# A change to a kernel

A Trainium2 kernel in raw Bass. Each change is traced through the code before it is run; then its result is given, and at the end why.

## The inputs

From the reference program:

~~~python
D_MODEL = 1024
BATCH = 1
SEQ = 256
DEPTH = 4
CHUNK = 64
QBLOCK = 128
ROPE_THETA = 10000.0
NORM_EPS = 1e-6
N_MIXERS = 3
A_HEADS = 8
A_QK_DIM = 64
A_V_DIM = 2 * A_QK_DIM
A_WIDTH = A_HEADS * A_V_DIM
A_QK_WIDTH = A_HEADS * 2 * A_QK_DIM
A_IN = 2 * A_QK_WIDTH + A_WIDTH + A_WIDTH
B_WIDTH = D_MODEL
B_CONV = 31
B_IN = 3 * B_WIDTH
C_HEADS = 8
C_NOPE = 128
C_ROPE = 64
C_QK = C_NOPE + C_ROPE
C_V = 128
C_Q_LORA = 256
C_KV_LORA = 128
C_WIDTH = C_HEADS * C_V
C_IN = C_Q_LORA + C_KV_LORA + C_ROPE + C_WIDTH
N_A = (DEPTH + 2) // 3
N_B = (DEPTH + 1) // 3
N_C = DEPTH // 3
DEPTH_2 = 2
N_EVEN = (DEPTH_2 + 1) // 2
N_ODD = DEPTH_2 // 2
N_Q_HEADS = 8
N_KV_HEADS = 2
HEAD_DIM = 64
Q_GROUP = N_Q_HEADS // N_KV_HEADS
WINDOW = 128
ATTN_BLOCK = 128
ALIBI_MAX = 8.0
CONV_WIDTH_B = D_MODEL // 2
CONV_GROUPS_B = 8
CONV_K_B = 3
Q_DIM = N_Q_HEADS * HEAD_DIM
KV_DIM = N_KV_HEADS * HEAD_DIM
EVEN_IN = Q_DIM + 2 * KV_DIM + 3 * CONV_WIDTH_B
EVEN_MIX = Q_DIM + CONV_WIDTH_B
def setup_inputs(seed=0):
    out = dict(first_inputs(seed))
    for name, value in second_inputs(seed + 1).items():
        if name != "x":
            out[name + "_2"] = value
    return out
def setup_inputs(seed=0):
    import zlib
    import numpy as np
    out = dict(_drawn_inputs(seed))
    spreads = {}
    factors = {'a_norm_g': 3.728,
     'a_q_norm_g': 4.632,
     'a_k_norm_g': 5.767,
     'a_sub_norm_g': 5.764,
     'b_norm_g': 5.924,
     'b_b_in': 8.0,
     'b_conv_b': 8.0,
     'b_ln_g': 8.0,
     'b_ln_b': 8.0,
     'c_norm_g': 5.523,
     'c_cq_norm_g': 8.0,
     'c_ckv_norm_g': 8.0,
     'c_q_norm_g': 8.0,
     'c_k_norm_g': 7.915,
     'norm_mix_2': 3.826,
     'norm_ffn_2': 21.504,
     'hy_q_gain_2': 64.0,
     'hy_k_gain_2': 64.0,
     'hy_sinks_2': 43.152,
     'rg_conv_b_2': 30.162,
     'rg_gate_a_b_2': 64.0,
     'rg_gate_x_b_2': 64.0}
    for name, (base, spread) in spreads.items():
        noise = np.random.default_rng([zlib.crc32(name.encode()), seed]).standard_normal(out[name].shape)
        drawn = base * np.exp(spread * noise) if base else spread * noise
        out[name] = __import__('jax').numpy.asarray(drawn.astype(out[name].dtype))
    for name, factor in factors.items():
        out[name] = (out[name] * factor).astype(out[name].dtype)
    return out
~~~

## The kernel

This version passes the check below. Parts that the changes do not touch are left out, as marked.

~~~python
from contextlib import ExitStack
import numpy as np
import concourse.bass as bass
from concourse import mybir
ALU = mybir.AluOpType
ACT = mybir.ActivationFunctionType
F32 = mybir.dt.float32
F32R = mybir.dt.float32r
I32 = mybir.dt.int32
U32 = mybir.dt.uint32
AX = mybir.AxisListType.X
P = 128
SEQ = 256
TILES = SEQ // P
D = 1024
# ... lines 16 to 18 left out
A_HEADS, A_QK, A_V = 8, 64, 128
A_LAMBDA_INIT = (0.8 - 0.6 * float(np.exp(-0.3 * 0)), 0.8 - 0.6 * float(np.exp(-0.3 * 3)))
CHUNK = 64
CONV_TAPS = 31
C_HEADS, C_NOPE, C_ROPE, C_V = 8, 128, 64, 128
# ... lines 24 to 26 left out
H_HEADS, H_KV_HEADS, H_DIM = 8, 2, 64
# ... lines 28 to 33 left out
D_FF = 3584
FF_STEP = 512
FF_STEPS = D_FF // FF_STEP
N_EXPERTS = 8
GRANULE = 2048
RAW = 6
SPLIT = 3
ITEMS = 16
# ... lines 42 to 72 left out
def constants(inputs):
    half = A_QK // 2
# ... lines 75 to 81 left out
    parts = {
# ... lines 83 to 93 left out
    at, col = {}, 0
    for name, a in parts.items():
        at[name] = (col, a.shape[1])
        col += a.shape[1]
    return np.ascontiguousarray(np.concatenate(list(parts.values()), axis=1).astype(np.float32)), at
class Banks:
    SHORT, LONG = 0, 4
    def __init__(self):
        self.turns = {0: 0, 4: 0}
        self.at = {}
# ... lines 104 to 106 left out
    def plan(self, name, ring=0, parts=False):
        n = self.turns[ring]
        self.turns[ring] += 1
        self.at[name] = (ring + n % 4, n // 4)
        self.order[name] = len(self.order)
        if parts:
            self.in_parts[name] = len(self.in_parts)
    def again(self, name, before):
        bank, use = self.at[before]
        self.at[name] = (bank, use + 1)
class Steps:
    def __init__(self, eng, sem):
        self.eng, self.sem, self.done = eng, sem, 0
    def link(self, instruction):
        self.done = self.done + 1
        instruction.then_inc(self.sem, 1)
        self.eng.wait_ge(self.sem, self.done)
A_FIRST = (0, 1, 2, 3, 6, 7)
A_BESIDE = (4, 5)
A_UNITS = A_FIRST + A_BESIDE
def a_order():
    order = []
    for n, u in enumerate(A_FIRST):
        order += [("product", 2 * u), ("product", 2 * u + 1)]
        before = A_FIRST[n - 1]
# ... lines 132 to 158 left out
    kind, u, half, t = piece
# ... lines 160 to 240 left out
    first, last = [("gates", h) for h in range(4)], [("gates", h) for h in range(4, R_HEADS)]
# ... lines 242 to 255 left out
    at = order.index(("down", FF_STEPS - 2, 1))
    return order[:at] + early + order[at:]
def moe_order():
    last = FF_STEPS - 1
    order = []
    for j in range(FF_STEPS + 1):
        if j < FF_STEPS:
            order += [("gate", j)]
        if 1 <= j <= last:
# ... lines 265 to 273 stand in the diff
        if j == last:
            order += [("down first", last - 1), ("turn", last), ("down second", last - 1)]
        elif j >= 1:
# ... lines 277 to 283 stand in the diff
MOE_SHORT = sum(kind != "index" and kind not in DOWN for kind, _ in moe_order())
assert MOE_SHORT % 4 == 0
def plan_banks():
    banks = Banks()
# ... lines 288 to 291 left out
        for kind, i in a_attention_order():
# ... lines 293 to 305 left out
        for kind, i in h_order() + h_attention_order():
# ... lines 307 to 327 left out
        for kind, i in c_order() + c_attention_order():
# ... lines 329 to 349 left out
        for kind, i in order:
# ... lines 351 to 355 left out
    for kind, i in b_order():
# ... lines 357 to 368 left out
    for kind, j, t in ffn_order():
# ... lines 370 to 373 left out
    for kind, i in r_order():
# ... lines 375 to 384 left out
    for i in range(2):
        banks.plan(("moe", "first", i), parts=True)
    for kind, j in moe_order():
# ... lines 388 to 400 stand in the diff
        self.number = 0
def packed(a):
    c, n = a.shape[0] // P, a.shape[1]
    return a.reshape(c, P, n).transpose(1, 0, 2).reshape(P, c * n)
def plan_granules(w, banks):
    granules, first = [], {}
# ... lines 407 to 418 left out
        last = (layer, kind, 2 * u + 1) if half == 1 else halves
        granules.append(Granule(rows(a, 4 * half, 4 * half + 4, col, 512), (4, 512), last, banks.ticks[(layer, kind, u, half)] - 1))
    def in_pieces(a, layer, kind, u):
        for half in range(2):
            in_piece(a, layer, kind, u, half, 512 * u)
    def whole(a, col, n, last, plain=False):
# ... lines 425 to 428 left out
    for layer in ("a0", "b", "c", "a1", "h", "ffn", "r"):
        first[layer] = len(granules)
# ... lines 431 to 471 left out
        if layer == "ffn":
            for kind, j, t in ffn_order():
                if kind in ("gate", "up") and t == 0:
                    halved(w[f"ffn_w_{kind}_2"][0], FF_STEP * j, FF_STEP, [(layer, kind, j, 0), (layer, kind, j, 1)])
                if kind == "down":
# ... lines 477 to 481 left out
                    else:
                        halves += 1
                        before = ("up", j + 1, 1) if j + half < FF_STEPS - 1 else ("turn", FF_STEPS - 1, 1)
# ... lines 485 to 501 left out
    for before, granule in zip(granules, granules[1:]):
# ... lines 503 to 507 left out
        self.high, self.low = high, low
    def __getitem__(self, index):
        return Parts(self.high[index], self.low[index])
    def rearrange(self, pattern, **sizes):
        return Parts(self.high.rearrange(pattern, **sizes), self.low.rearrange(pattern, **sizes))
class Buffers:
    pass
class Core:
    def __init__(self, nc, ctx, w, consts, const_at, out, banks, plan):
        self.nc, self.w, self.consts, self.out = nc, w, consts, out
        self.banks = banks
# ... lines 519 to 521 left out
        def sb(name, shape, dtype=F32):
            return ctx.enter_context(nc.sbuf_tensor(name, shape, dtype))
        def sem(name):
            return ctx.enter_context(nc.semaphore(name))
        self.psum = ctx.enter_context(nc.psum_tensor("psum", [P, 8, 512], F32))
        self.raw = sb("raw", [P, RAW, GRANULE])
        self.high = sb("high", [P, SPLIT, GRANULE], F32R)
        self.low = sb("low", [P, SPLIT, GRANULE], F32R)
        self.x = sb("x", [P, TILES, D])
        self.h = sb("h", [P, TILES, D])
        self.hT = Parts(sb("hT_high", [P, KC, SEQ], F32R), sb("hT_low", [P, KC, SEQ], F32R))
        self.yT = Parts(sb("yT_high", [P, KC, SEQ], F32R), sb("yT_low", [P, KC, SEQ], F32R))
# ... lines 534 to 542 stand in the diff
        self.best = sb("best", [P, TILES, 8], U32)
        self.carved = 0
# ... lines 545 to 547 left out
        self.ident, self.before, self.ones, self.mean = const("ident"), const("before"), const("ones"), const("mean")
        self.cos = const("cos").rearrange("p (t d) -> p t d", t=TILES)
        self.sin = const("sin").rearrange("p (t d) -> p t d", t=TILES)
        self.back, self.count, self.neghalf = const("back"), const("count"), const("neghalf")
        self.vecs = const("vecs").rearrange("p (c r) -> p c r", c=KC)
        self.first_const = const_at["cos"][0]
        at = 0
        def small(n):
            nonlocal at
            at += n
            return self.small[:, at - n:at]
# ... lines 559 to 564 left out
        self.out_eps = small(2 * GROUP)
        self.decay, self.negdecay = small(KC), small(KC)
        self.soft = [small(KC) for _ in range(6)]
# ... lines 568 to 574 stand in the diff
        self.sink_exp = small(4)
        self.out_ms, self.out_rstd = small(2 * GROUP), small(2 * GROUP)
        self.logits = small(TILES * 8)
        self.sorted = small(TILES * 8)
        self.first = small(TILES * 2)
        self.gap, self.both = small(TILES), small(TILES)
        self.share = small(TILES * 2)
        self.chosen = small(TILES * N_EXPERTS).rearrange("p (t e) -> p t e", t=TILES)
        self.weight = small(TILES * N_EXPERTS).rearrange("p (t e) -> p t e", t=TILES)
# ... lines 584 to 590 stand in the diff
        self.spread_landed = sem("spread_landed")
        self.lambdas_landed = sem("lambdas_landed")
# ... lines 593 to 602 left out
        self.part_ready = sem("part_ready")
# ... lines 604 to 610 left out
        self.ms_ready = sem("ms_ready")
        self.rstd_ready = sem("rstd_ready")
        self.h_ready = sem("h_ready")
        self.tile_squares = sem("tile_squares")
        self.rows_stored = sem("rows_stored")
        self.index_filled = sem("index_filled")
        self.gathered = sem("gathered")
        self.half_squares = sem("half_squares")
        self.tile_rstd = sem("tile_rstd")
        self.tile_scaled = sem("tile_scaled")
        self.added = set()
# ... lines 622 to 660 left out
        self.r_mixed = sem("r_mixed")
        self.r_gated = sem("r_gated")
# ... lines 663 to 668 stand in the diff
        self.late_keys_ready = sem("late_keys_ready")
    def reset_arena(self):
# ... lines 671 to 681 left out
    def bank(self, name):
        return self.psum[:, self.banks.at[name][0], :]
    def take(self, pe, name, more=0):
        b, use = self.banks.at[name]
        if use > 0:
            pe.wait_ge(self.freed[b], use + more)
    def fill(self, matmul, name):
        matmul.then_inc(self.filled[self.banks.at[name][0]], 1)
    def wait_filled(self, eng, name, more=0):
        b, use = self.banks.at[name]
        eng.wait_ge(self.filled[b], use + 1 + more)
    def release(self, instruction, name):
        instruction.then_inc(self.freed[self.banks.at[name][0]], 1)
    def wait_released(self, eng, name, more=0):
        b, use = self.banks.at[name]
        eng.wait_ge(self.freed[b], use + 1 + more)
    def wait_part(self, eng, name, more=0):
        eng.wait_ge(self.part_ready, self.banks.in_parts[name] + 1 + more)
# ... lines 700 to 706 left out
    def column(self, name, c, row=0):
# ... lines 708 to 719 left out
def sync_weights(k, sp):
    for t in range(TILES):
        sp.dma_start(k.x[:, t, :], k.w["x"][0].rearrange("(t p) d -> p t d", p=P)[:, t, :]).then_inc(k.x_landed[t], 16)
    sp.dma_start(k.const[:, 0:k.first_const], k.consts[:, 0:k.first_const]).then_inc(k.const_landed, 16)
    for g, granule in enumerate(k.granules):
        if g == 1:
            sp.dma_start(k.const[:, k.first_const:], k.consts[:, k.first_const:]).then_inc(k.rest_landed, 16)
            sp.dma_start(k.spread[:, :], k.w["spread"][:, 0:N_SPREAD].broadcast_to([P, N_SPREAD])).then_inc(k.spread_landed, 16)
        if g == 4:
            last_loads(k, sp)
        if g >= RAW:
            before = k.granules[g - RAW]
            if before.plain:
                k.wait_used(sp, before.last)
            else:
                sp.wait_ge(k.low_ready, before.number + 1)
        c, n = granule.shape
        sp.dma_start(k.raw[:, g % RAW, 0:c * n], k.w["weights"][g][:, 0:c * n]).then_inc(k.landed[g % RAW], 16)
def ahead(k, eng, name, limit=None):
    engine = "act" if eng is k.nc.scalar else "dve"
    step = name if isinstance(name, int) else k.banks.order[name]
    while k.split_so_far[engine] < len(k.granules):
        g = k.split_so_far[engine]
        granule = k.granules[g]
        if not granule.plain:
# ... lines 745 to 749 left out
            if engine == "act":
                if n >= SPLIT:
                    k.wait_used(eng, split_granules(k)[n - SPLIT].last)
# ... lines 753 to 763 left out
    high, low, raw = k.high[:, slot, 0:n], k.low[:, slot, 0:n], k.raw[:, raw_slot, 0:n]
# ... lines 765 to 774 left out
        high, low, raw = (a[:, g, n * c:n * (c + 1)] for a in (k.high, k.low, k.raw))
# ... lines 776 to 786 left out
def granule_parts(k, g, c):
    n, slot = k.granules[g].shape[1], k.granules[g].number % SPLIT
    parts = Parts(k.high[:, slot, 0:c * n], k.low[:, slot, 0:c * n])
    return parts.rearrange("p (c n) -> p c n", c=c)
def three_passes(pe, out, lhs, rhs, start, stop):
    pe.matmul(out, lhs.high, rhs.high, start=start, stop=False)
    pe.matmul(out, lhs.high, rhs.low, start=False, stop=False)
    return pe.matmul(out, lhs.low, rhs.high, start=False, stop=stop)
LAMBDAS_AT = 6144
def last_loads(k, sp):
# ... lines 797 to 799 left out
    sp.dma_start(k.router[:, :, :], k.w["moe_router_2"][0].rearrange("(c p) e -> p c e", p=P)).then_inc(k.router_landed, 16)
def rope_tables(k, v, steps, tables, gain, tile_tables=True):
    half = A_QK // 2
# ... lines 803 to 808 left out
    steps = k.engine_steps["dve"]
# ... lines 810 to 843 left out
def high_parts(k, act, n, parts):
    gain = NORM_GAIN[n]
    for i in parts:
        name = ("norm", n, i)
        k.wait_filled(act, name)
        for c in (2 * i, 2 * i + 1):
            last = act.activation(k.hT.high[:, c, :], k.bank(name)[:, SEQ * (c % 2):SEQ * (c % 2 + 1)], ACT.Copy,
                                  scale=k.column(gain[0], c, gain[1]))
# ... lines 852 to 861 left out
def half_squares(k, act, layer, half):
    for t in range(TILES):
        k.wait_released(act, (layer, "out", 2 * half + t))
        place = 2 * half + t
        last = act.activation(k.h[:, t, 512 * half:512 * (half + 1)], k.x[:, t, 512 * half:512 * (half + 1)], ACT.Square,
                              scale=float(D) ** -0.5, accum_out=k.half_ms[:, place:place + 1])
# ... lines 868 to 887 left out
def last_rows_squares(k, v, half):
    cols = slice(512 * half, 512 * (half + 1))
# ... lines 890 to 895 left out
        if k.banks.order[name] not in k.added:
# ... lines 897 to 902 left out
def tiled_scalar(k, act, n, x_from):
    at, layer = tiled_at(n), x_from[0][0]
# ... lines 905 to 914 left out
    for half in range(2):
        cols = slice(512 * half, 512 * (half + 1))
# ... lines 917 to 926 left out
    at, steps = tiled_at(n), k.engine_steps["pool"]
# ... lines 928 to 936 left out
    at = tiled_at(n)
# ... lines 938 to 1037 left out
        steps = k.engine_steps["pool"]
# ... lines 1039 to 1067 left out
def wait_normed(k, pe, parts):
    n, done = k.normed
# ... lines 1070 to 1072 left out
def products(k, pe, names, g, lhs, kc, n, first=0, halves=2, ready=None, turn=None):
    for half in range(halves):
# ... lines 1075 to 1107 left out
    for half in range(2):
# ... lines 1109 to 1113 left out
def out_tensor(k, pe, layer, ready=None):
    g = k.first_granule[NEXT_LAYER[layer]] - 4
    for n in range(2):
        products(k, pe, [(layer, "out", 2 * n), (layer, "out", 2 * n + 1)], g + 2 * n, k.yT, KC, 512, ready=ready if n == 0 else None,
                 turn=RAW_NORM.get(layer) if n == 1 else None)
# ... lines 1119 to 1138 left out
ATTENTIONS = {"a0": 0, "c": 1, "a1": 2, "h": 3}
WEIGHTED = {"a0": 0, "a1": 1}
SCORE_SCALE = {"c": C_QK ** -0.5, "h": H_DIM ** -0.5}
# ... lines 1142 to 1157 left out
    b.gate = k.carve(TILES, A_HEADS * A_V)
# ... lines 1159 to 1168 left out
    first = 8 * (2 * (head // 4) + t) + 2 * (head % 4) + m
    return k.q_root[:, first:first + n]
STAGED = {"a0": (8, 0), "c": (12, 12), "a1": (16 + 8, 16), "h": (28, 28)}
GROUP_MS = {"a0": 0, "c": 8, "a1": 26, "h": 34}
Q_EPS = A_QK * EPS
def a_piece(k, pe, layer, piece):
    kind, u, half, t = piece
# ... lines 1176 to 1186 left out
        at = 4 * half + c
        last = three_passes(pe, k.bank(name), lhs[:, at, P * t:P * (t + 1)], w[:, c, :], at == 0, at == KC - 1)
# ... lines 1189 to 1196 left out
    for kind, i in a_order():
# ... lines 1198 to 1215 left out
    base = ITEMS * ATTENTIONS[layer]
# ... lines 1217 to 1261 left out
    for kind, i in a_order():
        name = (layer, kind, i)
        bank = k.bank(name)
# ... lines 1265 to 1297 left out
    scale = token_scale(k, act, 3 if layer == "a1" else 0, t)
# ... lines 1299 to 1305 left out
    base = ITEMS * ATTENTIONS[layer]
# ... lines 1307 to 1349 left out
    steps = k.engine_steps["dve"]
    probs, weights, turned = attention_buffers(k)
    base = ITEMS * ATTENTIONS[layer]
# ... lines 1353 to 1413 left out
    steps = k.engine_steps["dve"]
# ... lines 1415 to 1450 left out
    half = A_QK // 2
# ... lines 1452 to 1463 left out
    half = A_QK // 2
# ... lines 1465 to 1482 left out
    steps = k.engine_steps["pool"]
# ... lines 1484 to 1486 left out
        cols = slice(8 * (i % 4), 8 * (i % 4 + 1))
# ... lines 1488 to 1495 left out
        cols = slice(GROUP * (g % 2), GROUP * (g % 2 + 1))
# ... lines 1497 to 1507 left out
    b.gate = k.carve(KC, SEQ)
# ... lines 1509 to 1523 left out
        for half in range(2):
# ... lines 1525 to 1530 left out
    for kind, i in b_order():
# ... lines 1532 to 1564 left out
    for i, (kind, pair) in enumerate(B_PRODUCTS):
# ... lines 1566 to 1572 left out
        for half in range(2):
# ... lines 1574 to 1603 left out
    steps = k.engine_steps["dve"]
# ... lines 1605 to 1611 left out
        for half in range(2):
# ... lines 1613 to 1636 left out
        for half in range(2):
# ... lines 1638 to 1688 left out
    b.gate = k.carve(TILES, C_WIDTH)
# ... lines 1690 to 1705 left out
    kind, u, half, t = piece
# ... lines 1707 to 1720 left out
        at = 4 * half + c
        last = three_passes(pe, k.bank(name), lhs[:, at, P * t:P * (t + 1)], w[:, c, :], at == 0, at == KC - 1)
# ... lines 1723 to 1729 left out
    for kind, i in c_order():
# ... lines 1731 to 1734 left out
        bank = k.bank(name)
# ... lines 1736 to 1812 left out
    for kind, i in c_order():
# ... lines 1814 to 1823 left out
        bank = k.bank(name)
# ... lines 1825 to 1836 left out
        if kind in ("q", "kv"):
# ... lines 1838 to 1877 left out
    base = ITEMS * ATTENTIONS["c"]
# ... lines 1879 to 1905 left out
    steps = k.engine_steps["dve"]
# ... lines 1907 to 1910 left out
    base = GROUP_MS["c"]
    turns = [(kind, i) for kind, i in c_order() if kind in ("low", "q", "kv")]
    def roots(n, m):
        first = 8 * ((base + n) % 4)
        return k.group_rstd[:, first:first + m]
    def reduce(n):
        kind, i = turns[n]
# ... lines 1918 to 1920 left out
        last = v.tensor_reduce(k.group_ms[:, col:col + 2], squares[:, 0:2 * C_NOPE].rearrange("p (h n) -> p h n", h=2), AX, ALU.add)
# ... lines 1922 to 1928 left out
        bank, low, root = k.bank(name), b.low[:, i, :], roots(n, 3)
# ... lines 1930 to 1939 left out
        bank, tile = k.bank(name), slice(P * i, P * (i + 1))
# ... lines 1941 to 1950 left out
        half = C_ROPE // 2
# ... lines 1952 to 1992 left out
    steps = k.engine_steps["dve"]
    base, scale = ITEMS * ATTENTIONS["c"], SCORE_SCALE["c"]
# ... lines 1995 to 2041 left out
    half = C_ROPE // 2
# ... lines 2043 to 2051 left out
    for kind, i in c_order():
        if kind in ("low", "q", "kv"):
# ... lines 2054 to 2088 left out
        last = three_passes(pe, out, w[:, c, P * half:P * (half + 1)], k.hT[:, c, :], c == 0, c == KC - 1)
    if half == 1:
        k.fill(last, name)
def h_piece(k, pe, piece, turn=False):
    u, half, t = piece
# ... lines 2094 to 2104 left out
        last = three_passes(pe, k.bank(name), k.yT[:, 4 * half + c, P * t:P * (t + 1)], w[:, c, :], half == 1 and c == 0, half == 0 and c == 3)
# ... lines 2106 to 2114 left out
    for kind, i in h_order():
        name = ("h", kind, i)
        if kind in ("q", "kv"):
# ... lines 2118 to 2180 left out
    for kind, i in h_order():
# ... lines 2182 to 2186 left out
        bank = k.bank(name)
# ... lines 2188 to 2190 left out
        if kind in ("q", "kv"):
# ... lines 2192 to 2204 left out
    base = ITEMS * ATTENTIONS["h"]
# ... lines 2206 to 2237 left out
def h_vector(k, v):
    b = h_buffers(k)
    steps = k.engine_steps["dve"]
# ... lines 2241 to 2246 left out
        kind, i = turns[n]
# ... lines 2248 to 2272 left out
    def convolve(i):
# ... lines 2274 to 2279 left out
        for tap in range(H_TAPS):
            for c in (2 * i, 2 * i + 1):
                window, weight = b.padded[:, c, tap:tap + SEQ], k.column("hy_conv_w_2", c, tap)
# ... lines 2283 to 2306 left out
    base, scale = ITEMS * ATTENTIONS["h"], SCORE_SCALE["h"]
# ... lines 2308 to 2376 left out
def ffn_tensor(k, pe):
    b = ffn_buffers(k)
    g = k.first_granule["ffn"]
    for kind, j, t in ffn_order():
# ... lines 2381 to 2390 left out
        if kind == "down":
# ... lines 2392 to 2397 left out
            def down(g, half, n, t, first, final):
# ... lines 2399 to 2559 left out
def r_vector(k, v):
# ... lines 2561 to 2568 left out
    def conv(pair):
        ahead(k, v, ("r", "x", pair))
        k.wait_released(v, ("r", "x", pair))
        for tap in range(R_TAPS):
            for c in (2 * pair, 2 * pair + 1):
                window, weight = b.padded[:, c, tap:tap + SEQ], k.column("rg_conv_w_2", c, tap)
# ... lines 2575 to 2606 left out
    def mixed(pairs):
        v.wait_ge(steps.sem, steps.done)
# ... lines 2609 to 2635 left out
SLOTS = P
# ... lines 2637 to 2652 left out
def short_turns(t):
    return (MOE_SHORT // 4) * t
def more_rounds(k, eng, one_round):
    eng.wait_ge(k.work_ready, 1)
# ... lines 2657 to 2663 left out
def table_entry(k, eng, i):
    at = k.work[0:1, i:i + 1] if isinstance(i, int) else k.work[0:1, bass.ds(i, 1)]
    return eng.value_load(at, min_val=0, max_val=N_EXPERTS - 1)
# ... lines 2667 to 2684 left out
def round_number(k, i, t):
    before = k.granules[-1]
    return before.number + 1 + i + ROUND * t
def load_round(k, sp, t, expert):
    for i, (kind, j, half, _, _) in enumerate(ROUND_GRANULES):
        slot = (k.first_granule["moe"] + i) % RAW
        sp.wait_ge(k.low_ready, round_number(k, i - RAW, t) + 1)
        src = k.w["moe_weights"][bass.ds(expert, 1), i].rearrange("e p n -> (e p) n")
        sp.dma_start(k.raw[:, slot, :], src).then_inc(k.landed[slot], 16)
def split_one(k, eng, i, t):
    first = k.first_granule["moe"]
    if eng is k.nc.scalar:
        eng.wait_ge(k.landed[(first + i) % RAW], 16 * ((first + i) // RAW + 1) + 16 * (ROUND // RAW) * t)
    split(k, eng, round_number(k, i, 0) % SPLIT, (first + i) % RAW, GRANULE, round_number(k, i, t))
def wait_round_used(k, eng, i, t):
# ... lines 2700 to 2702 left out
    else:
        k.wait_filled(eng, ("moe",) + last, short_turns(t) if last[0] != "expert" else t)
# ... lines 2705 to 2707 left out
def split_round(k, eng, done, index, t):
    while done < ROUND and ROUND_GRANULES[done - SPLIT][4] < index:
        if eng is k.nc.scalar:
            wait_round_used(k, eng, done - SPLIT, t)
# ... lines 2712 to 2714 left out
def split_next(k, eng, i, t):
    if eng is k.nc.scalar:
        wait_round_used(k, eng, ROUND - SPLIT + i, t)
    split_one(k, eng, i, t + 1)
# ... lines 2719 to 2722 left out
def moe_pool(k, pool):
    b = moe_buffers(k)
    rows = k.w["rows"]
# ... lines 2726 to 2736 stand in the diff
    k.take(pe, "logits")
    for half in range(2):
# ... lines 2739 to 2759 left out
    k.fill(pe.matmul(bank[:, 0:8], k.ones, chosen1, start=False, stop=True), "totals")
    pe.wait_ge(k.h_ready, 2 * (len(NORM_GAIN) - len(UNSCALED) - len(TILED)))
# ... lines 2762 to 2775 stand in the diff
def scatter_tensor(k, pe, b, i, t):
    half, tile = i // 2, i % 2
    name = ("moe", "scatter", i)
# ... lines 2779 to 2785 stand in the diff
def gather_tensor(k, pe, b, name, i, more):
    k.take(pe, name, more)
    for c in range(4 * i, 4 * i + 4):
        for tile in range(TILES):
            last = pe.matmul(k.bank(name)[:, P * (c % 4):P * (c % 4 + 1)], k.h[:, tile, P * c:P * (c + 1)],
                             b.placed[:, tile, :], start=(tile == 0), stop=(tile == TILES - 1))
    k.fill(last, name)
def gather_scalar(k, act, b, name, i, more):
    k.wait_filled(act, name, more)
    for c in range(4 * i, 4 * i + 4):
        last = act.activation(b.tokens.high[:, c, :], k.bank(name)[:, P * (c % 4):P * (c % 4 + 1)], ACT.Copy,
                              scale=k.column("norm_ffn_2", c, 1))
    last.then_inc(k.part_ready, 1)
def gather_vector(k, v, b, name, i, more, more_parts):
    k.wait_filled(v, name, more)
    k.wait_part(v, name, more_parts)
    for c in range(4 * i, 4 * i + 4):
        last = v.scalar_tensor_tensor(b.tokens.low[:, c, :], k.bank(name)[:, P * (c % 4):P * (c % 4 + 1)],
                                      k.column("norm_ffn_2", c, 1), b.tokens.high[:, c, :].bitcast(F32), ALU.mult, ALU.subtract)
    k.release(last, name)
def turn_rows(k, pe, b, name, i, more):
    k.take(pe, name, more)
# ... lines 2808 to 2814 stand in the diff
    for kind, i in moe_order():
        name = ("moe", kind, i)
        if kind in ("gate", "up"):
            for half in range(2):
                pe.wait_ge(k.low_ready, round_number(k, i_granule, t) + 1)
                if kind == "gate" and i == 0:
                    if first:
                        k.wait_released(pe, ("moe", "first", half))
                    else:
                        k.wait_released(pe, ("moe", "gather", half), short_turns(t - 1))
# ... lines 2825 to 2830 left out
                if half == 0:
# ... lines 2832 to 2842 stand in the diff
            k.fill(last, name)
        if kind == "turn":
            k.wait_released(pe, ("moe", "up", i), more)
            k.take(pe, name, more)
            for c in range(4):
                last = pe.transpose(k.bank(name)[:, P * c:P * (c + 1)], b.hidden[:, i % 2, P * c:P * (c + 1)], k.ident)
# ... lines 2849 to 2866 stand in the diff
                start, stop = i == 0 and half == 0, i == FF_STEPS - 1 and half == 1
# ... lines 2868 to 2882 left out
def round_parts(k, i, c):
    slot = round_number(k, i, 0) % SPLIT
    parts = Parts(k.high[:, slot, :], k.low[:, slot, :])
    return parts.rearrange("p (c n) -> p c n", c=c)
def moe_scalar(k, act):
    b = moe_buffers(k)
    split_first(k, act)
    act.wait_ge(k.gap_ready, 1)
# ... lines 2891 to 2902 stand in the diff
                    k.wait_released(act, ("moe", "up", i - 2), more)
                k.wait_filled(act, name, more)
                k.release(act.activation(b.silu[:, i % 2, :], k.bank(name), ACT.Silu), name)
# ... lines 2906 to 2921 stand in the diff
        one_round(t, True)
    one_round(N_EXPERTS - 1, False)
# ... lines 2924 to 2929 stand in the diff
    b = moe_buffers(k)
# ... lines 2931 to 2933 left out
    k.wait_filled(v, "token logits")
    k.release(v.tensor_copy(k.logits, k.bank("token logits")[:, 0:TILES * 8]), "token logits")
    k.wait_released(v, "token logits")
# ... lines 2937 to 2941 left out
    v.wait_ge(steps.sem, steps.done)
# ... lines 2943 to 2945 left out
    v.wait_ge(steps.sem, steps.done)
# ... lines 2947 to 2960 left out
    def put(expert, second):
        for tile in range(TILES):
            column = k.place[:, second, tile, expert:expert + 1] if isinstance(expert, int) else \
                k.place[:, second, tile, bass.ds(expert, 1)]
            v.tensor_scalar(b.placed[:, tile, :], k.count, 1.0, column, ALU.add, ALU.is_equal).then_inc(k.placed, 1)
# ... lines 2966 to 2978 left out
    steps.link(v.tensor_tensor(k.weight, k.one_hot[:, :, 0, :], k.one_hot[:, :, 1, :], ALU.add))
    over, upto, match = k.over[:, 0:8], k.over[:, 8:16], k.over[:, 16:24]
    listed = k.over[:, 24:24 + N_WORK]
# ... lines 2982 to 2991 stand in the diff
        steps.link(v.tensor_copy(listed[:, 0:1], upto[:, 7:8]))
        for r in range(N_EXPERTS):
            steps.link(v.scalar_tensor_tensor(match, upto, float(r + 1), over, ALU.is_equal, ALU.mult))
            steps.link(v.tensor_tensor_reduce(match, match, k.count[:, 0:8], 1.0, 0.0, ALU.mult, ALU.add, listed[:, r + 1:r + 2]))
        v.tensor_copy(k.work[:, 0:N_WORK], listed).then_inc(k.work_ready, 1)
# ... lines 2997 to 3061 stand in the diff
LAYERS = ("a0", "b", "c", "a1", "h", "ffn", "r", "moe")
def build(nc, w, consts, const_at, out, banks, plan, layers=LAYERS):
# ... lines 3064 to 3117 left out
def store(k, sp, layers):
    rows = k.out[0].rearrange("(t p) d -> p t d", p=P)
    if layers[-1] == "moe":
        for i in range(4):
            moe_wait_scatter(k, sp, i)
            half, tile = i // 2, i % 2
            cols = slice(512 * half, 512 * (half + 1))
            sp.dma_start(rows[:, tile, cols], k.x[:, tile, cols]).then_inc(k.stored, 16)
        sp.wait_ge(k.stored, 64)
        return
    for name in out_names(layers[-1]):
        k.wait_released(sp, name)
    sp.dma_start(rows, k.x[:, :, :]).then_inc(k.stored, 16)
    sp.wait_ge(k.stored, 16)
INPUTS = ("x", "moe_router_2")
WEIGHTS = ("a_w_in", "a_w_out", "b_w_in", "b_w_out", "c_w_in", "c_w_uq", "c_w_ukv", "c_w_out", "hy_w_in_2", "hy_w_out_2",
# ... lines 3134 to 3150 left out
def kernel(**inputs):
# ... lines 3152 to 3160 left out
    plan = plan_granules({name: np.asarray(inputs[name]) for name in WEIGHTS}, banks)
# ... lines 3162 to 3166 left out
    arrays["in_spread"] = spread_row(inputs)
    w["spread"] = nc.dram_tensor("in_spread", arrays["in_spread"].shape, F32, kind="ExternalInput").ap()
# ... lines 3169 to 3174 stand in the diff
    results = run_bass_kernel_spmd(nc, [arrays], core_ids=[0])
    return results.results[0]["out_x"]
~~~

## The check

Each version is built for the chip and then run in the instruction-level simulator with its race detector on. The run must end, and the outputs must be finite and agree with the reference within bounds. A version can fail by a data race, a semaphore race, a deadlock, NaN or inf, wrong values, a read of memory that it has not written, or a refusal by the build. The simulator fills memory that was never written with NaN and refuses most reads of bytes that still belong to an earlier tile.

## Change 1, to the kernel above

~~~diff
--- before.py
+++ after.py
@@ -265,9 +265,9 @@
             order += [("turn", j - 1)]
         if j < FF_STEPS:
             order += [("up", j)]
-        if j == 0:
+        if j == 1:
             order += [("unplace", 0)]
-        if j == 1:
+        if j == 2:
             order += [("index", 0)]
         if j == FF_STEPS:
             order += [("gather", 0), ("gather", 1)]
@@ -277,7 +277,6 @@
             order += [("down", j - 1)]
     return order
 DOWN = {"down": (0, 1), "down first": (0,), "down second": (1,)}
-HELD = (("down first", FF_STEPS - 2), ("turn", FF_STEPS - 1))
 RAW_NORM = {"b": 2, "c": 3, "h": 5, "r": 7}
 RAW_NORMS = tuple(RAW_NORM.values())
 UNSCALED = (0, 2, 3, 5)
@@ -388,13 +387,13 @@
         if kind != "index" and kind not in DOWN:
             banks.plan(("moe", kind, j), parts=kind in ("gather", "turn"))
     for half in range(2):
-        banks.plan(("moe", "expert", half), Banks.LONG, parts=True)
+        banks.plan(("moe", "expert", half), Banks.LONG)
     for i in range(2):
         banks.plan(("moe", "scatter", i), Banks.LONG)
     for i in range(2):
         banks.again(("moe", "scatter", 2 + i), ("moe", "scatter", i))
     return banks
-MOE_PARTS = 4 + FF_STEPS
+MOE_PARTS = 2 + FF_STEPS
 class Granule:
     def __init__(self, src, shape, last, step, plain=False):
         self.src, self.shape, self.last, self.step, self.plain = src, shape, last, step, plain
@@ -534,9 +533,10 @@
         self.const = sb("const", [P, consts.shape[1]])
         self.spread = sb("spread", [P, N_SPREAD])
         self.arena = sb("arena", [P, ARENA])
-        self.small = sb("small", [P, 672])
+        self.small = sb("small", [P, 704])
         self.work = sb("work", [P, 16], I32)
         self.index = sb("index", [P, 1], mybir.dt.uint32)
+        self.row_index = sb("row_index", [P, 1], mybir.dt.uint32)
         self.router = sb("router", [P, KC, N_EXPERTS])
         self.router_parts = Parts(sb("router_high", [P, KC, N_EXPERTS], F32R), sb("router_low", [P, KC, N_EXPERTS], F32R))
         self.late_keys = sb("late_keys", [P, 2 * P], F32R)
@@ -568,7 +568,9 @@
         self.group_ms, self.group_rstd = small(4 * 8), small(4 * 8)
         self.top, self.lowest, self.sums, self.inverse = small(4), small(4), small(4), small(4)
         self.ratio = small(2)
-        self.token_id = small(2)
+        self.token = small(3 * TILES).rearrange("p (t c) -> p t c", t=TILES)
+        self.spare_row, self.minus_spare_row = small(3), small(1)
+        self.row_weight = small(1)
         self.b_eps = small(1)
         self.c_sums = small(ITEMS)
         self.h_sums, self.h_sink_exps, self.h_neg_sinks = small(ITEMS), small(ITEMS), small(H_HEADS)
@@ -584,7 +586,7 @@
         self.place = small(2 * TILES * N_EXPERTS).rearrange("p (s t e) -> p s t e", s=2, t=TILES)
         self.over = small(5 * 8)
         self.one_hot = small(2 * TILES * N_EXPERTS).rearrange("p (t k e) -> p t k e", t=TILES, k=2)
-        assert at <= 672
+        assert at <= 704
         self.x_landed = [sem(f"x_landed_{t}") for t in range(TILES)]
         self.const_landed = sem("const_landed")
         self.rest_landed = sem("rest_landed")
@@ -663,6 +665,13 @@
         self.r_high_ready = sem("r_high_ready")
         self.routed = sem("routed")
         self.placed = sem("placed")
+        self.tokens_ready = sem("tokens_ready")
+        self.pairs_filled = sem("pairs_filled")
+        self.rows_known = sem("rows_known")
+        self.base_stored = sem("base_stored")
+        self.scattered = sem("scattered")
+        self.x_back = sem("x_back")
+        self.last_high = sem("last_high")
         self.gap_ready = sem("gap_ready")
         self.share_ready = sem("share_ready")
         self.work_ready = sem("work_ready")
@@ -2726,11 +2735,23 @@
     pool.wait_ge(k.h_ready, 2 * (len(NORM_GAIN) - len(UNSCALED) - len(TILED)))
     pool.dma_start(rows.rearrange("(t p) d -> p t d", p=P), k.h[:, :, :]).then_inc(k.rows_stored, 16)
     pool.wait_ge(k.rows_stored, 16)
+    base = k.w["base"]
+    pool.dma_start(base[0:SEQ, :].rearrange("(t p) d -> p t d", p=P), k.x[:, :, :]).then_inc(k.base_stored, 16)
+    pool.dma_start(base[SEQ:SEQ + SLOTS, :], k.x[:, 0, :]).then_inc(k.base_stored, 16)
+    pool.wait_ge(k.base_stored, 32)
     for t in range(N_EXPERTS - 1):
         k.wait_released(pool, ("moe", "unplace", 0), short_turns(t))
         pool.indirect_dma_start(b.rows, None, rows, bass.IndirectOffsetOnAxis(ap=k.index[:, 0:1], axis=0)).then_inc(k.gathered, 16)
+        for half in range(2):
+            k.wait_released(pool, ("moe", "expert", half), t)
+        pool.indirect_dma_start(base, bass.IndirectOffsetOnAxis(ap=k.row_index[:, 0:1], axis=0), k.x[:, 0, :], None,
+                                compute_op=ALU.add).then_inc(k.scattered, 16)
+    pool.wait_ge(k.scattered, 16 * (N_EXPERTS - 1))
+    pool.dma_start(k.x[:, :, :], base[0:SEQ, :].rearrange("(t p) d -> p t d", p=P)).then_inc(k.x_back, 16)
+def late_turns(t):
+    return 2 * (t - (N_EXPERTS - 1))
 def moe_wait_scatter(k, sp, i):
-    k.wait_released(sp, ("moe", "scatter", i), (k.more + (N_EXPERTS - 1)) * 2)
+    k.wait_released(sp, ("moe", "scatter", i), k.more * 2)
 def moe_tensor(k, pe):
     b = moe_buffers(k)
     pe.wait_ge(k.router_low_ready, 1)
@@ -2762,14 +2783,17 @@
     pe.wait_ge(k.placed, 2)
     for i in range(2):
         gather_tensor(k, pe, b, ("moe", "first", i), i, 0)
-    moe_round_tensor(k, pe, b, 0, None, True)
+    moe_round_tensor(k, pe, b, 0, True)
     with pe.Fori(1, N_EXPERTS - 1) as t:
-        moe_round_tensor(k, pe, b, t, t - 1, True)
-    moe_round_tensor(k, pe, b, N_EXPERTS - 1, N_EXPERTS - 2, False)
+        moe_round_tensor(k, pe, b, t, True)
+    moe_round_tensor(k, pe, b, N_EXPERTS - 1, False)
     for i in range(4):
         scatter_tensor(k, pe, b, i, N_EXPERTS - 1)
     def whole_round(t, _):
-        moe_round_tensor(k, pe, b, t, None, False)
+        pe.wait_ge(k.placed, 2 * t + 2)
+        for i in range(2):
+            gather_tensor(k, pe, b, ("moe", "gather", i), i, short_turns(t - 1))
+        moe_round_tensor(k, pe, b, t, False)
         for i in range(4):
             scatter_tensor(k, pe, b, i, t)
     more_rounds(k, pe, whole_round)
@@ -2779,7 +2803,7 @@
     if i == 0:
         k.wait_released(pe, ("moe", "unplace", 0), short_turns(t))
     k.wait_released(pe, ("moe", "expert", half), t)
-    k.take(pe, name, 2 * t)
+    k.take(pe, name, late_turns(t))
     cols = slice(512 * half, 512 * (half + 1))
     pe.matmul(k.bank(name), b.unplaced[:, tile, :], b.out.high[:, cols], start=True, stop=False)
     k.fill(pe.matmul(k.bank(name), b.unplaced[:, tile, :], b.out.low[:, cols], start=False, stop=True), name)
@@ -2808,7 +2832,7 @@
     for c in range(4 * i, 4 * i + 4):
         last = pe.transpose(k.bank(name)[:, P * (c % 4):P * (c % 4 + 1)], b.rows[:, P * c:P * (c + 1)], k.ident)
     k.fill(last, name)
-def moe_round_tensor(k, pe, b, t, before, by_rows):
+def moe_round_tensor(k, pe, b, t, by_rows):
     more = short_turns(t)
     first = isinstance(t, int) and t == 0
     i_granule = 0
@@ -2832,11 +2856,14 @@
                     last.then_inc(k.half_done, 1)
                 i_granule += 1
             k.fill(last, name)
-            if i == 0 and before is not None:
-                half = 0 if kind == "gate" else 1
-                for tile in range(TILES):
-                    scatter_tensor(k, pe, b, 2 * half + tile, before)
-        if kind == "unplace":
+        if kind == "unplace" and by_rows:
+            pe.wait_ge(k.tokens_ready, t + 1)
+            k.take(pe, name, more)
+            out = k.bank(name)[:, 2 * P:2 * P + 3]
+            for tile in range(TILES):
+                pe.matmul(out, b.placed[:, tile, :], k.token[:, tile, :], start=(tile == 0), stop=False)
+            pe.matmul(out, k.ident, k.spare_row, start=False, stop=True).then_inc(k.pairs_filled, 1)
+        if kind == "unplace" and not by_rows:
             k.take(pe, name, more)
             for tile in range(TILES):
                 last = pe.transpose(k.bank(name)[:, P * tile:P * (tile + 1)], b.placed[:, tile, :], k.ident)
@@ -2849,18 +2876,14 @@
             k.fill(last, name)
         if kind == "index" and by_rows:
             pe.wait_ge(k.placed, 2 * t + 4)
-            out = k.bank(("moe", "unplace", 0))[:, 2 * P:2 * P + 1]
+            out = k.bank(("moe", "unplace", 0))[:, 2 * P + 4:2 * P + 5]
             for tile in range(TILES):
-                last = pe.matmul(out, b.placed[:, tile, :], k.token_id[:, tile:tile + 1], start=(tile == 0), stop=(tile == TILES - 1))
-            last.then_inc(k.index_filled, 1)
+                last = pe.matmul(out, b.placed[:, tile, :], k.token[:, tile, 0:1], start=(tile == 0), stop=(tile == TILES - 1))
+            k.fill(last, ("moe", "unplace", 0))
         if kind == "gather" and by_rows:
             if i == 0:
                 pe.wait_ge(k.gathered, 16 * t + 16)
             turn_rows(k, pe, b, name, i, more)
-        if kind == "gather" and not by_rows:
-            if i == 0:
-                pe.wait_ge(k.placed, 2 * t + 4)
-            gather_tensor(k, pe, b, name, i, more)
         if kind in DOWN:
             k.wait_released(pe, ("moe", "turn", i), more)
             for half in DOWN[kind]:
@@ -2891,12 +2914,12 @@
     act.activation(k.both, k.gap, ACT.Exp).then_inc(k.share_ready, 1)
     for i in range(2):
         gather_scalar(k, act, b, ("moe", "first", i), i, 0)
-    def one_round(t, pipelined):
+    def one_round(t, by_rows):
         more = short_turns(t)
         done = SPLIT
         for index, (kind, i) in enumerate(moe_order()):
             name = ("moe", kind, i)
-            if (kind, i) not in HELD:
+            if (kind, i) != ("turn", FF_STEPS - 1):
                 done = split_round(k, act, done, index, t)
             if kind == "gate":
                 if i >= 2:
@@ -2906,16 +2929,25 @@
             if kind == "turn":
                 k.wait_filled(act, name, more)
                 act.activation(b.hiddenT.high[:, i % 2, :], k.bank(name), ACT.Copy).then_inc(k.part_ready, 1)
-            if kind == "gather":
+            if kind == "gather" and by_rows:
                 gather_scalar(k, act, b, name, i, more)
-        if pipelined:
+        if by_rows:
             split_next(k, act, 0, t)
             split_next(k, act, 1, t)
+            act.wait_ge(k.rows_known, t + 1)
+            if isinstance(t, int):
+                act.wait_ge(k.base_stored, 32)
+            else:
+                act.wait_ge(k.scattered, 16 * t)
         for half in range(2):
             name = ("moe", "expert", half)
+            cols = slice(512 * half, 512 * (half + 1))
             k.wait_filled(act, name, t)
-            act.activation(b.out.high[:, 512 * half:512 * (half + 1)], k.bank(name), ACT.Copy).then_inc(k.part_ready, 1)
-        if pipelined:
+            if by_rows:
+                k.release(act.activation(k.x[:, 0, cols], k.bank(name), ACT.Copy, scale=k.row_weight), name)
+            else:
+                act.activation(b.out.high[:, cols], k.bank(name), ACT.Copy).then_inc(k.last_high, 1)
+        if by_rows:
             split_next(k, act, 2, t)
     one_round(0, True)
     with act.Fori(1, N_EXPERTS - 1) as t:
@@ -2924,6 +2956,8 @@
     def whole_round(t, _):
         for i in range(SPLIT):
             split_one(k, act, i, t)
+        for i in range(2):
+            gather_scalar(k, act, b, ("moe", "gather", i), i, short_turns(t - 1))
         one_round(t, False)
     more_rounds(k, act, whole_round)
 def moe_vector(k, v):
@@ -2982,10 +3016,16 @@
     k.wait_filled(v, "totals")
     k.release(v.tensor_scalar(over, k.bank("totals")[:, 0:8], CAP, None, ALU.is_gt), "totals")
     k.wait_released(v, "totals")
-    steps.link(v.tensor_tensor_reduce(b.hidden[:, 1, 0:P], k.ident, k.count, 1.0, 0.0, ALU.mult, ALU.add, k.token_id[:, 0:1]))
-    v.tensor_scalar(k.token_id[:, 1:2], k.token_id[:, 0:1], float(P), None, ALU.add).then_inc(steps.sem, 1)
-    steps.done += 1
-    v.wait_ge(steps.sem, steps.done)
+    v.memset(k.token, 1.0)
+    steps.link(v.memset(k.spare_row, 0.0))
+    steps.link(v.tensor_tensor_reduce(b.hidden[:, 1, 0:P], k.ident, k.count, 1.0, 0.0, ALU.mult, ALU.add, k.token[:, 0, 0:1]))
+    v.tensor_scalar(k.token[:, 1, 0:1], k.token[:, 0, 0:1], float(P), None, ALU.add)
+    v.tensor_scalar(k.spare_row[:, 0:1], k.token[:, 0, 0:1], float(SEQ), None, ALU.add)
+    steps.link(v.tensor_scalar(k.minus_spare_row, k.token[:, 0, 0:1], -1.0, -float(SEQ), ALU.mult, ALU.add))
+    def weigh(expert):
+        column = k.weight[:, :, expert:expert + 1] if isinstance(expert, int) else k.weight[:, :, bass.ds(expert, 1)]
+        v.tensor_copy(k.token[:, :, 1:2], column).then_inc(k.tokens_ready, 1)
+    weigh(0)
     def list_work():
         steps.link(v.memset(listed[:, N_WORK - 1:N_WORK], 0.0))
         steps.link(v.tensor_tensor_scan(upto, k.ones[:, 0:8], over, 0.0, ALU.mult, ALU.add))
@@ -2997,65 +3037,69 @@
     def scatter(t, expert, i):
         half, tile = i // 2, i % 2
         name = ("moe", "scatter", i)
-        k.wait_filled(v, name, 2 * t)
+        k.wait_filled(v, name, late_turns(t))
         part = k.x[:, tile, 512 * half:512 * (half + 1)]
         weight = k.weight[:, tile, expert:expert + 1] if isinstance(expert, int) else k.weight[:, tile, bass.ds(expert, 1)]
         k.release(v.scalar_tensor_tensor(part, k.bank(name), weight, part, ALU.mult, ALU.add), name)
-    def one_round(t, before, next_expert, next_second, pipelined, by_rows):
+    def one_round(t, by_rows):
         more, more_parts = short_turns(t), MOE_PARTS * t
         done = SPLIT
         for index, (kind, i) in enumerate(moe_order()):
             name = ("moe", kind, i)
-            if (kind, i) not in HELD:
+            if (kind, i) != ("turn", FF_STEPS - 1):
                 done = split_round(k, v, done, index, t)
-            if kind == "gate" and i == 0 and before is not None:
-                for tile in range(TILES):
-                    scatter(before, before, tile)
             if kind == "up":
                 k.wait_filled(v, name, more)
                 k.wait_released(v, ("moe", "gate", i), more)
                 if i >= 2:
                     k.wait_filled(v, ("moe", "turn", i - 2), more)
                 k.release(v.tensor_tensor(b.hidden[:, i % 2, :], k.bank(name), b.silu[:, i % 2, :], ALU.mult), name)
-                if i == 0 and before is not None:
-                    for tile in range(TILES):
-                        scatter(before, before, 2 + tile)
-            if kind == "unplace":
+            if kind == "unplace" and by_rows:
+                v.wait_ge(k.pairs_filled, t + 1)
+                if not isinstance(t, int):
+                    v.wait_ge(k.scattered, 16 * t)
+                found = k.bank(name)[:, 2 * P:2 * P + 3]
+                v.scalar_tensor_tensor(k.row_index[:, 0:1], found[:, 2:3], k.minus_spare_row, found[:, 0:1], ALU.mult, ALU.add)
+                v.tensor_copy(k.row_weight, found[:, 1:2]).then_inc(k.rows_known, 1)
+                put(t + 1, 0)
+                weigh(t + 1)
+            if kind == "unplace" and not by_rows:
                 k.wait_filled(v, name, more)
-                copied = v.tensor_copy(b.unplaced, k.bank(name)[:, 0:TILES * P].rearrange("p (t q) -> p t q", t=TILES))
-                if not by_rows:
-                    k.release(copied, name)
-                put(next_expert, next_second)
+                k.release(v.tensor_copy(b.unplaced, k.bank(name)[:, 0:TILES * P].rearrange("p (t q) -> p t q", t=TILES)), name)
             if kind == "index" and by_rows:
                 name = ("moe", "unplace", 0)
-                v.wait_ge(k.index_filled, t + 1)
-                k.release(v.tensor_copy(k.index[:, 0:1], k.bank(name)[:, 2 * P:2 * P + 1]), name)
+                k.wait_filled(v, name, more)
+                k.release(v.tensor_copy(k.index[:, 0:1], k.bank(name)[:, 2 * P + 4:2 * P + 5]), name)
             if kind == "turn":
                 k.wait_part(v, name, more_parts)
                 k.release(v.tensor_tensor(b.hiddenT.low[:, i % 2, :], k.bank(name), b.hiddenT.high[:, i % 2, :].bitcast(F32),
                                           ALU.subtract), name)
-            if kind == "gather":
+            if kind == "gather" and by_rows:
                 gather_vector(k, v, b, name, i, more, more_parts)
-        if pipelined:
-            split_next(k, v, 0, t)
-            split_next(k, v, 1, t)
+        if by_rows:
+            for i in range(SPLIT):
+                split_next(k, v, i, t)
+            return
         for half in range(2):
             name = ("moe", "expert", half)
             cols = slice(512 * half, 512 * (half + 1))
-            k.wait_part(v, name, more_parts)
+            v.wait_ge(k.last_high, late_turns(t) + half + 1)
             k.release(v.tensor_tensor(b.out.low[:, cols], k.bank(name), b.out.high[:, cols].bitcast(F32), ALU.subtract), name)
-        if pipelined:
-            split_next(k, v, 2, t)
-    one_round(0, None, 1, 0, True, True)
+    one_round(0, True)
     list_work()
     with v.Fori(1, N_EXPERTS - 1) as t:
-        one_round(t, t - 1, t + 1, 0, True, True)
-    v.wait_ge(k.work_ready, 1)
-    one_round(N_EXPERTS - 1, N_EXPERTS - 2, table_entry(k, v, 1), 1, False, False)
+        one_round(t, True)
+    one_round(N_EXPERTS - 1, False)
+    v.wait_ge(k.x_back, 16)
     for i in range(4):
         scatter(N_EXPERTS - 1, N_EXPERTS - 1, i)
     def whole_round(t, r):
-        one_round(t, None, table_entry(k, v, r + 2), 1, False, False)
+        put(table_entry(k, v, r + 1), 1)
+        for i in range(SPLIT):
+            split_one(k, v, i, t)
+        for i in range(2):
+            gather_vector(k, v, b, ("moe", "gather", i), i, short_turns(t - 1), MOE_PARTS * (t - 1))
+        one_round(t, False)
         for i in range(4):
             scatter(t, table_entry(k, v, r + 1), i)
     more_rounds(k, v, whole_round)
@@ -3169,6 +3213,7 @@
     consts, const_at = constants(inputs)
     arrays["in_constants"] = consts
     const_ap = nc.dram_tensor("in_constants", consts.shape, F32, kind="ExternalInput").ap()
+    w["base"] = nc.dram_tensor("base", (SEQ + SLOTS, D), F32, kind="Internal").ap()
     w["rows"] = nc.dram_tensor("rows", (SEQ, D), F32, kind="Internal").ap()
     out = nc.dram_tensor("out_x", (1, SEQ, D), F32, kind="ExternalOutput").ap()
     build(nc, w, const_ap, const_at, out, banks, plan)
~~~

### Trace

1. Hunks in order.
- `moe_order`: `unplace` moves to j == 1 and `index` to j == 2. `HELD` goes.
- Banks: `expert` leaves `in_parts`, and `MOE_PARTS` becomes 2 + 7 = 9.
- Core: `small` grows to 704. New: `row_index`, `token`, `spare_row`, `minus_spare_row`, `row_weight` and seven semaphores.
- Pool: stores x into DRAM `base`, scatter-adds `k.x[:, 0, :]` there seven times, then loads x back through `x_back`.
- PE: `scatter_tensor` runs only from round 7 on. `unplace` becomes three matmuls into columns 256..258, `index` writes column 260, and whole rounds gather first.
- Scalar: by-rows rounds write the weighted expert output into `k.x[:, 0, cols]`; late rounds count `last_high`.
- Vector: new constants, `weigh`, `row_index` and `row_weight`; late rounds scatter.
- Kernel: DRAM tensor `base`, 384 x 1024.

2. Does the short ring still close? Short entries per round: 7 gate, 7 turn, 7 up, 1 unplace, 2 gather = 24, so 6 uses per bank. After `unplace` come gate 2, turn 1, up 2, then `index`, then gate 3, which takes the unplace bank again. `index` precedes gate 3 on PE, so the fill and vector's release come from entries issued before the take is needed.

3. Is the unplace bank filled once per round? By rows, `unplace` increments only `pairs_filled`, and `index` does `k.fill(last, ("moe", "unplace", 0))`. In late rounds `unplace` fills and `index` is skipped. One fill each way, one release each way.

4. Can PE's `index` write collide with vector's read of `found`? PE waits `placed >= 2t + 4`. Vector issues `put(t + 1, 0)` after both reads of `found`, and VectorE is a strict FIFO. Round 0: the first put gives 2, the next 4; round 6 reaches 16. A whole round at t = 8 waits 18, reached by its own put. The counts match.

5. Token data. `weigh(0)` makes `tokens_ready` 1 and round t waits t + 1. `weigh(t + 1)` follows `pairs_filled >= t + 1`, so PE has finished reading column 1; `index` reads column 0 only. The memset of `token` precedes the linked memset of `spare_row`, and id writes come after. `spare_row` is [p + 256, 0, 0], and `minus_spare_row` is -(p + 256). All are written before `weigh(0)`'s increment.

6. Values in `found`: column 0 = id + p + 256 for a filled slot and p + 256 for an empty one; column 1 = weight or 0; column 2 = 1 or 0. The intended result is id or p + 256, unique within one DMA, as scatter-add needs. The maximum is 383, inside the 384 rows.

7. Are the operands of that computation legal? The line is `v.scalar_tensor_tensor(k.row_index[:, 0:1], found[:, 2:3], k.minus_spare_row, found[:, 0:1], ALU.mult, ALU.add)`, with `found = k.bank(name)[:, 2 * P:2 * P + 3]`. `k.bank` returns `self.psum`. So in0 and in1 are both tensor inputs from PSUM; only `minus_spare_row` is an SBUF pointer scalar. The Trainium skill's PSUM page allows a VectorE instruction at most one tensor input from PSUM; with two, the second reads as zeros and no error is reported. The exemption for pointer scalars does not cover in1. The other printed vector lines that touch a bank and take two tensor inputs (`hidden`, `hiddenT.low`, `tokens.low`, `out.low`, `scatter`) each pair one bank operand with SBUF operands. This is a rule violation on every schedule, in round 0 already.

8. What follows if it is not refused? In1 as zero gives -(p + 256) for filled slots and 0 for empty ones. Filled slots would carry a negative value into a uint32 row index, and the scatter would go wrong or out of bounds. A checker that enforces operand rules would stop it earlier. The printed lines do not show which happens; a simulator that reads both inputs would give the intended index.

9. WAR on `row_index`, `row_weight` and `k.x[:, 0]`. Vector and scalar wait `scattered >= 16 * t` in rounds 1 to 6. Scalar in round 0 waits `base_stored >= 32`. Scatter t is issued after both `expert` releases, so `scattered` cannot run ahead of scalar's wait. `rows_known >= t + 1` orders `row_weight` and `row_index` before their use. Successive accumulates are ordered through scalar's wait, as the DMA page's accumulate warning requires.

10. x back. Pool waits 16 * 7 = 112 and loads x; vector waits `x_back >= 16` before the round 7 scatter. Pool reads x for `base` only after `h_ready`, which follows the norm over final x. Both base stores share one semaphore, but only the total, 32, is awaited.

11. Parts. `part_ready` adds 7 turns and 2 gathers, 9 per round. Round 7 adds only 7, and vector then waits only for turns. A whole round at t = 8 first adds the two gathers under `MOE_PARTS * 7`, completing the count. `last_high` uses 0 + half + 1 in round 7 and 2 + half + 1 at t = 8; scalar adds 2 per late round.

12. Long ring. Expert banks are used once per round with `more = t`. Scatter banks are used twice per late round, and `late_turns` gives 0 at 7 and 2 at 8. `moe_wait_scatter` uses `k.more * 2`, which agrees.

13. Splits. Vector now does `split_next` 0, 1, 2 together. Scalar's third follows the expert copies, which need only PE's fill, `rows_known` and the earlier scatter (in round 0 the `base` stores), none of which waits for these splits of vector. No cycle is visible. Dropping ("down first", 5) from the held set makes scalar wait there for the half that PE finishes in that same entry, before turn 6; the body of `split_round` is partly left out.

14. `small`: 11 columns added, 2 removed, net 9, against 32 more allowed. The scatter-add is issued from Pool, where accumulating DMAs belong.

15. Weighing. Semaphore counts, banks and DRAM ordering close. The one fault is the double PSUM read in step 7, certain on every schedule. The likeliest first sign is a refusal of the instruction while the kernel is built; failing that, a wrong or out-of-range scatter index. A pass remains possible only if neither the builder nor the simulator holds the rule. The forecast is a build refusal.

Verdict before the run: the build refuses it (chance of passing: 34 in 100).

### Result

The version was refused by the build.

~~~text
ValueError: I-11873: both tensor inputs of this Vector instruction are in PSUM, and the engine takes the second as zeros. Copy one of them to SBUF first
  line 3220, in kernel: results = run_bass_kernel_spmd(nc, [arrays], core_ids=[0])
~~~

## Trying a fix

Step 7 found this fault. The message's Vector instruction is the one that writes `k.row_index`, with `found[:, 2:3]` and `found[:, 0:1]` as its two PSUM tensor inputs. Swapping the 0/1 column with `k.minus_spare_row` makes it a pointer scalar, without a new buffer or wait.

~~~diff
--- before.py
+++ after.py
@@ -3060,5 +3060,5 @@
                     v.wait_ge(k.scattered, 16 * t)
                 found = k.bank(name)[:, 2 * P:2 * P + 3]
-                v.scalar_tensor_tensor(k.row_index[:, 0:1], found[:, 2:3], k.minus_spare_row, found[:, 0:1], ALU.mult, ALU.add)
+                v.scalar_tensor_tensor(k.row_index[:, 0:1], k.minus_spare_row, found[:, 2:3], found[:, 0:1], ALU.mult, ALU.add)
                 v.tensor_copy(k.row_weight, found[:, 1:2]).then_inc(k.rows_known, 1)
                 put(t + 1, 0)
~~~

The product commutes, so the index stays id for a filled slot and p + 256 for an empty one. Only `found[:, 0:1]` remains a PSUM tensor input; the PSUM pointer scalar does not count. No semaphore count or space total moves. The refusal hid everything that a run would test: the scatter-add ordering, the late rounds and the splits. Their printed counts close, but left-out wait helpers leave some risk, so a pass is more likely than not. Chance of passing: 76 in 100.

The patched version passed the check.

The run confirms the cause and the swap. The build accepts the instruction and the whole check passes, though the patched version was not run on a chip. The patch cures the fault: it computes the intended index with one PSUM tensor input, and gives up no overlap and no part of the change. It leaves the semaphore `index_filled`, which no printed line uses any longer; that line could go.

## Why change 1 failed

A VectorE instruction may take at most one tensor input from PSUM. With two, the second is read as zeros; pointer scalars do not count. The Trainium skill's page on PSUM gives this rule. Before the change the index needed no arithmetic: `index` filled one column, and one `tensor_copy` with a single PSUM input moved it to `k.index`, so no second bank operand arose.

On a chip. The build refuses this version, so no program exists and nothing reaches a chip.

The trace in hindsight. The forecast was right, by the true cause. Step 7 decided it: it followed `found` through `k.bank` to `self.psum`, and separated tensor inputs from the pointer scalar. Step 8 left open whether anything enforces the rule; the message settles that the build does.

The recounts hold: 24 short entries and 6 uses per bank, `placed` at 4, 16 and 18, 9 parts per round, `scattered` at 112, net 9 columns in `small`. Step 10's claim about final x, the take of gate 3's bank in step 2 and step 13's account of the splits rest partly on left-out lines. The patched version keeps those parts, so its run supports them in the simulator. No second fault showed.

To carry over. When a change adds a Vector instruction with two tensor inputs, or changes where one of them lies, trace both, through any local alias, to their memory. At most one may be in PSUM, and a pointer scalar does not count towards that.
